# A change to a kernel

A Trainium2 kernel in raw Bass. Each change is traced through the code before it is run; then its result is given, and at the end why.

## The inputs

From the reference program:

~~~python
D_MODEL = 2048
BATCH = 1
SEQ = 256
DEPTH = 2
N_MIXERS = 2
N_S5 = (DEPTH + 1) // 2
N_DSA = DEPTH // 2
S5_GROUP = 16
S5_GROUPS = D_MODEL // S5_GROUP
S5_STATE = 64
DT_MIN = 0.001
DT_MAX = 0.1
N_HEADS = 16
HEAD_DIM = D_MODEL // N_HEADS
IDX_HEADS = 16
IDX_DIM = 64
TOPK_MAX = 256
Q_BLOCK = 128
ROPE_THETA = 10000.0
DSA_IN = 3 * D_MODEL + IDX_HEADS * IDX_DIM + IDX_HEADS + IDX_DIM
D_FF = ((8 * D_MODEL // 3 + 255) // 256) * 256
ALPHA = (2.0 * DEPTH) ** 0.25
BETA = (8.0 * DEPTH) ** -0.25
LN_EPS = 1e-5
kernel_name = "hybrid_s5_dsa_deepnorm_adaln"
_drawn_inputs = setup_inputs
def setup_inputs(seed: int = 0) -> dict:
    key = jax.random.key(seed)
    ks = jax.random.split(key, 24)
    f32 = jnp.float32
    D = D_MODEL
    def nrm(k, shape, scale):
        return jax.random.normal(k, shape, f32) * scale
    x = nrm(ks[0], (BATCH, SEQ, D), 1.0)
    c = nrm(ks[1], (BATCH, D), 1.0)
    positions = (jax.random.randint(ks[2], (BATCH, 1), 0, 4096) + jnp.arange(SEQ)[None, :]).astype(jnp.int32)
    ada_w = nrm(ks[3], (DEPTH, D, 6 * D), 0.1 * D ** -0.5)
    ada_b = nrm(ks[4], (DEPTH, 6 * D), 0.01)
    ln_g = 1.0 + nrm(ks[5], (DEPTH, 2, D), 0.02)
    ln_b = nrm(ks[6], (DEPTH, 2, D), 0.02)
    s5_in_w = nrm(ks[7], (N_S5, D, D), D ** -0.5)
    n_idx = jnp.arange(S5_STATE, dtype=f32)
    s5_a_re = -0.5 * jnp.exp(nrm(ks[8], (N_S5, S5_GROUPS, S5_STATE), 0.05))
    s5_a_im = math.pi * n_idx + nrm(ks[9], (N_S5, S5_GROUPS, S5_STATE), 0.05)
    s5_log_dt = jax.random.uniform(ks[10], (N_S5, S5_GROUPS), f32, math.log(DT_MIN), math.log(DT_MAX))
    s5_b_re = nrm(ks[11], (N_S5, S5_GROUPS, S5_STATE, S5_GROUP), (2 * S5_GROUP) ** -0.5)
    s5_b_im = nrm(ks[12], (N_S5, S5_GROUPS, S5_STATE, S5_GROUP), (2 * S5_GROUP) ** -0.5)
    s5_c_re = nrm(ks[13], (N_S5, S5_GROUPS, S5_GROUP, S5_STATE), S5_STATE ** -0.5)
    s5_c_im = nrm(ks[14], (N_S5, S5_GROUPS, S5_GROUP, S5_STATE), S5_STATE ** -0.5)
    s5_d = nrm(ks[15], (N_S5, D), 1.0)
    s5_glu_w = nrm(ks[16], (N_S5, D, 2 * D), D ** -0.5)
    s5_glu_w = s5_glu_w.at[:, :, :D].multiply(BETA)
    s5_glu_b = nrm(ks[17], (N_S5, 2 * D), 0.01)
    dsa_in_w = nrm(ks[18], (N_DSA, D, DSA_IN), D ** -0.5)
    dsa_out_w = nrm(ks[19], (N_DSA, D, D), BETA * D ** -0.5)
    ffn_w_in = nrm(ks[20], (DEPTH, D, 2 * D_FF), D ** -0.5)
    ffn_w_out = nrm(ks[21], (DEPTH, D_FF, D), BETA * D_FF ** -0.5)
    return {"x": x, "c": c, "positions": positions, "ada_w": ada_w, "ada_b": ada_b,
            "ln_g": ln_g, "ln_b": ln_b, "s5_in_w": s5_in_w, "s5_a_re": s5_a_re, "s5_a_im": s5_a_im,
            "s5_log_dt": s5_log_dt, "s5_b_re": s5_b_re, "s5_b_im": s5_b_im, "s5_c_re": s5_c_re,
            "s5_c_im": s5_c_im, "s5_d": s5_d, "s5_glu_w": s5_glu_w, "s5_glu_b": s5_glu_b,
            "dsa_in_w": dsa_in_w, "dsa_out_w": dsa_out_w, "ffn_w_in": ffn_w_in, "ffn_w_out": ffn_w_out}
def setup_inputs(seed=0):
    import zlib
    import numpy as np
    out = dict(_drawn_inputs(seed))
    spreads = {}
    factors = {'ada_b': 4.95,
     's5_a_re': 64.0,
     's5_a_im': 36.584,
     's5_log_dt': 37.856,
     's5_b_re': 48.496,
     's5_b_im': 51.208,
     's5_c_re': 49.584,
     's5_c_im': 49.576,
     's5_glu_b': 8.0}
    for name, (base, spread) in spreads.items():
        noise = np.random.default_rng([zlib.crc32(name.encode()), seed]).standard_normal(out[name].shape)
        drawn = base * np.exp(spread * noise) if base else spread * noise
        out[name] = __import__('jax').numpy.asarray(drawn.astype(out[name].dtype))
    for name, factor in factors.items():
        out[name] = (out[name] * factor).astype(out[name].dtype)
    return out
~~~

## The kernel

This version passes the check below. Parts that the changes do not touch are left out, as marked.

~~~python
from contextlib import ExitStack
import numpy as np
import concourse.bass as bass
from concourse import mybir
F32 = mybir.dt.float32
F32R = mybir.dt.float32r
I32 = mybir.dt.int32
ALU = mybir.AluOpType
ACT = mybir.ActivationFunctionType
AXX = mybir.AxisListType.X
ds = bass.ds
P = 128
SEQ = 256
TOK = SEQ // P
D = 2048
KT = D // P
# ... lines 17 to 29 left out
NB = 512
UK = 2
KEY_K = 8
KEY_W = IDX_HEADS + IDX_DIM
RING = 4
CW = 1024
HALVES = D // CW
AW = 512
AU = D // P
VUNITS = HALVES * AU
FRONT = 2 * VUNITS
# ... lines 41 to 49 stand in the diff
          (5 * G, 1, 3 * D, None, 6 * KT), (7 * G, 1, 5 * D, 1, None)]
CHUNKS = SEQ // 2
HALF = CHUNKS // 2
LEAD = 16
PIECES = ((0, 0), (1, 0), (0, HALF), (1, HALF))
PAIRS = GROUPS // 2
TWO_PI = 6.283185307179586
# ... lines 57 to 65 left out
    for at, dim in ((0, HD), (HD // 2, IDX_DIM)):
# ... lines 67 to 75 left out
def build(nc, x, c, positions, ada_w, ada_b, ln_g, ln_b, s5_in_w, s5_a_re, s5_a_im, s5_log_dt, s5_b_re, s5_b_im,
          s5_c_re, s5_c_im, s5_d, s5_glu_w, s5_glu_b, dsa_in_w, dsa_out_w, ffn_w_in, ffn_w_out, consts, out):
    ctx = ExitStack()
    with ctx:
        K = 1024
# ... lines 81 to 85 left out
        for name, size in (("xz", 16 * K), ("aT_hi", 16 * K), ("aT_lo", 16 * K), ("w_raw", 16 * K), ("w_hi", 16 * K),
                           ("w_lo", 16 * K), ("hT_hi", 16 * K), ("hT_lo", 16 * K), ("growA", 8 * K), ("growB", 8 * K),
                           ("ada_raw", 16 * K), ("ada_acc", 4 * K), ("brow", 4 * K), ("lnrow", 8 * K), ("stgA", 4 * K),
                           ("stgB", 4 * K), ("uT", 16 * K), ("ident", 512), ("ones", 512), ("parT", 512),
                           ("sin", 768), ("cos", 768), ("modcol", 768), ("phase", 3 * K), ("small", 768),
                           ("more", 8 * K)):
# ... lines 92 to 94 left out
        def at(name, where, shape, dtype=F32, plus=0):
            return nc.alloc_sbuf_tensor_at(name, shape, dtype, offset=base + MAP[where] + plus)
        xz = at("xz", "xz", [P, TOK, D])
        hT_hi = at("hT_hi", "hT_hi", [P, KT, SEQ], F32R)
        hT_lo = at("hT_lo", "hT_lo", [P, KT, SEQ], F32R)
        aT_hi = at("aT_hi", "aT_hi", [P, KT, SEQ], F32R)
        aT_lo = at("aT_lo", "aT_lo", [P, KT, SEQ], F32R)
        w_raw = at("w_raw", "w_raw", [P, RING, UK, NB])
# ... lines 103 to 105 left out
        w_lo_more = at("w_lo_more", "ada_raw", [P, RING, UK, NB], F32R)
        last_row = at("last_row", "hT_hi", [P, 4, 2, NB])
        grow = at("grow", "growA", [P, 2 * D])
        ada_raw = at("ada_raw", "ada_raw", [P, ARING, AW])
        ada_acc = at("ada_acc", "ada_acc", [P, 2, AW])
        brow = at("brow", "brow", [P, AW])
# ... lines 112 to 118 stand in the diff
        early_acc = at("early_acc", "uT", [P, EARLY, AW], plus=12 * K)
        Ddiag = at("Ddiag", "more", [P, KT, P])
        gate_row = at("gate_row", "stgB", [P, NB])
        gate_bias = at("gate_bias", "stgB", [P, NB], plus=2 * K)
        lnrow = at("lnrow", "lnrow", [P, 2, 2, NB])
        glub = at("glub", "lnrow", [P, 2, NB])
        stg = [at("stgA", "stgA", [P, TOK, NB]), at("stgB", "stgB", [P, TOK, NB])]
# ... lines 126 to 132 left out
        dcol = at("dcol", "small", [P, KT], plus=64)
        scol = at("scol", "small", [P, KT], plus=128)
        bcol = at("bcol", "small", [P, KT], plus=192)
        stats = at("stats", "small", [P, TOK, 4, 6], plus=256)
        mv = at("mv", "small", [P, TOK, 2], plus=448)
        rstd = at("rstd", "small", [P, TOK, 2], plus=480)
        wic = at("wic", "small", [P, TOK, IDX_HEADS], plus=512)
        soft = at("soft", "small", [P, 4, 4], plus=640)
        uT = at("uT", "uT", [P, KT, SEQ])
        glu_raw = [at(f"glu_raw{n}", ("aT_hi", "aT_lo")[n % 4 // 2], [P, UK, NB], plus=n // 4 * 8 * K + n % 2 * 4 * K)
                   for n in range(KT // UK)]
        st = at("st", "w_hi", [P, CHUNKS, 2, 4, 2, 8])
        Btab = [[at(f"B{d}_{ri}_tab", w, [P, KT, P], plus=ri * 8 * K) for ri in range(2)] for d, w in ((0, "aT_hi"), (1, "aT_lo"))]
        Ctab = [[at(f"C{d}_{ri}_tab", "growB", [P, KT, P], plus=(2 * d + ri) * 8 * K) for ri in range(2)] for d in range(2)]
        K0 = at("K0", "lnrow", [P, KT, P])
        prod = at("prod", "phase", [P, 2, 2, 4, 2, 8])
        tmp = at("tmp", "phase", [P, 2, 4, 2, 8], plus=1024)
        square = at("square", "phase", [P, 3, PAIRS])
        lam1 = at("lam1", "phase", [P, 2, PAIRS], plus=1536)
        lam4 = at("lam4", "phase", [P, 2, 2, 4, 2, 8], plus=2048)
        Bnat = [at("Bnat_re", "w_hi", [P, STATE, GSIZE]), at("Bnat_im", "w_hi", [P, STATE, GSIZE], plus=4 * K)]
        Cnat = [at("Cnat_re", "w_hi", [P, KT, STATE], plus=8 * K), at("Cnat_im", "w_hi", [P, KT, STATE], plus=12 * K)]
        Bbar = [at("Bbar_re", "w_lo", [P, GSIZE, 2, STATE]), at("Bbar_im", "w_lo", [P, GSIZE, 2, STATE], plus=8 * K)]
        Btmp = [at("Btmp0", "aT_hi", [P, STATE, GSIZE]), at("Btmp1", "aT_hi", [P, STATE, GSIZE], plus=4 * K)]
        Bdiag = [at("Bdiag_re", "hT_hi", [P, PAIRS, 2, GSIZE]), at("Bdiag_im", "hT_hi", [P, PAIRS, 2, GSIZE], plus=8 * K)]
        Cmask = [at("Cmask_re", "hT_lo", [P, KT, 2, STATE]), at("Cmask_im", "hT_lo", [P, KT, 2, STATE], plus=8 * K)]
        BLdiag = [at("BLdiag_re", "w_lo", [P, PAIRS, 2, GSIZE]), at("BLdiag_im", "w_lo", [P, PAIRS, 2, GSIZE], plus=8 * K)]
        wide_tmp = [at("wide_tmp0", "w_hi", [P, PAIRS, 2 * GSIZE]), at("wide_tmp1", "w_hi", [P, PAIRS, 2 * GSIZE], plus=8 * K)]
        scratch = [0]
        def pre(name, shape, dtype=F32):
            t = at(name, "uT", shape, dtype, plus=scratch[0])
# ... lines 164 to 174 left out
        staged = [at(f"staged{n}", "uT", [P, 4, SEQ], plus=scratch[0] + n * 4 * K) for n in range(2)]
# ... lines 176 to 194 left out
        assert scratch[0] <= 16 * K
# ... lines 196 to 198 left out
        kiT = at("kiT", "phase", [P, SEQ], plus=2048)
# ... lines 200 to 202 left out
        score = at("score", "stgA", [P, 2, SEQ])
        relu = at("relu", "stgA", [P, 2, SEQ], plus=2 * K)
        off = at("off", "stgB", [P, TOK, SEQ], plus=2 * K)
        best = at("best", "small", [P, 8], plus=704)
        picked = at("picked", "small", [P, AW // P], plus=736)
        logit = at("logit", "stgA", [P, 4, SEQ])
        probT = at("probT", "stgB", [P, 2, SEQ])
        prob = [at("prob0", "stgB", [P, SEQ], plus=2 * K), at("prob1", "stgB", [P, SEQ], plus=3 * K),
                at("prob2", "phase", [P, SEQ], plus=2 * K), at("prob3", "sin", [P, SEQ])]
# ... lines 212 to 216 left out
        def sem(name):
            return ctx.enter_context(nc.semaphore(name))
        w_landed = [sem(f"w_landed{n}") for n in range(RING)]
        w_hi_ready, w_lo_ready, w_used = sem("w_hi_ready"), sem("w_lo_ready"), sem("w_used")
        raw_landed = [sem(f"raw_landed{n}") for n in range(KT // UK)]
        ada_landed = [sem(f"ada_landed{n}") for n in range(ARING)]
# ... lines 223 to 229 stand in the diff
        T_full, T_hi, T_free = sem("T_full"), sem("T_hi"), sem("T_free")
        rope_ready, rows_landed, row_used = sem("rope_ready"), [sem("rows_landed0"), sem("rows_landed1")], sem("row_used")
        glub_landed, sigmoid_done = sem("glub_landed"), sem("sigmoid_done")
        xn_ready, scale_ready, h_hi, h_ready = sem("xn_ready"), sem("scale_ready"), sem("h_hi"), sem("h_ready")
        var_ready, std_ready = sem("var_ready"), sem("std_ready")
        gained, half_full, last_landed = sem("gained"), sem("half_full"), sem("last_landed")
        dve = sem("dve")
        const_ready, constants = sem("const_ready"), sem("constants")
        x_landed, in_landed, b_landed, cm_landed = sem("x_landed"), sem("in_landed"), sem("b_landed"), sem("cm_landed")
        pe_prep, act_prep, dve_prep = sem("pe_prep"), sem("act_prep"), sem("dve_prep")
        lam_ready, lam_turned, lam_spread, cmask_ready = sem("lam_ready"), sem("lam_turned"), sem("lam_spread"), sem("cmask_ready")
        c_turned, c_stored, bbar_ready, bbar_turned = sem("c_turned"), sem("c_stored"), sem("bbar_ready"), sem("bbar_turned")
        bdiag_ready, b_turned, b_stored = sem("bdiag_ready"), sem("b_turned"), sem("b_stored")
        scaled_ready, scaled_turned, scaled_stored = sem("scaled_ready"), sem("scaled_turned"), sem("scaled_stored")
        pair_full, pair_masked, c_scaled = sem("pair_full"), sem("pair_masked"), sem("c_scaled")
        part_free, part_added = [sem("part_free0"), sem("part_free1")], sem("part_added")
        bu_full, bu_read_act, bu_read_dve = sem("bu_full"), sem("bu_read_act"), sem("bu_read_dve")
        rec, y_full, gelu_done, g_hi, s5_done = (
            sem("rec"), sem("y_full"), sem("gelu_done"), sem("g_hi"), sem("s5_done"))
        diag_ready, x_scaled = sem("diag_ready"), sem("x_scaled")
        gbias_landed, gate_ready, gate_full, gate_done = sem("gbias_landed"), sem("gate_ready"), sem("gate_full"), sem("gate_done")
        idx_full, idx_relu, idx_read = sem("idx_full"), sem("idx_relu"), sem("idx_read")
        key_raw, key_turned = sem("key_raw"), sem("key_turned")
        lg_read = sem("lg_read")
        lg_full, lg_ready, exp_done, p_ready, pT_full, pT_ready, o_full, o_hi, o_ready = (
            sem("lg_full"), sem("lg_ready"), sem("exp_done"), sem("p_ready"), sem("pT_full"), sem("pT_ready"),
            sem("o_full"), sem("o_hi"), sem("o_ready"))
        out_ready, out_landed = sem("out_ready"), sem("out_landed")
        class Run:
            def __init__(self, kind, n, w, col, row=0, units=KT // UK, layer=0, part=0, ada=(), dense=None, before=None):
                self.kind, self.n, self.w, self.row, self.units = kind, n, w, row, units
                self.col = col
                self.step = 2 * NB if col[1] - col[0] == NB else NB
                self.layer, self.part, self.before = layer, part, before
                self.ada, self.dense = list(ada), dense
# ... lines 265 to 271 stand in the diff
        for layer in range(DEPTH):
            if layer == 1:
                runs += [Run("rope", 4, dsa_in_w[0], (0, NB), layer=1, dense=(22, 3, 4, 19), before="ln"),
                         Run("idx", 1, dsa_in_w[0], (3 * D, 3 * D + NB), layer=1, ada=[(0, 1, 25)]),
                         Run("ki", 1, dsa_in_w[0], (3 * D + IDX_HEADS * IDX_DIM, 0), units=KT // KEY_K, layer=1),
                         Run("v", 2, dsa_in_w[0], (2 * D, 2 * D + NB), layer=1, dense=(26, 1, 6, 0)),
# ... lines 278 to 285 stand in the diff
                         Run("z", 2, ffn_w_out[layer], (0, NB), row=done * NB, units=2 * n, layer=layer, part=part,
                             ada=z_ada, dense=(21, 1, 13, 0) if (layer, part) == (0, 2) else None)]
                done += n
        attn_out_chunks = 27
        attn_out = next(r for r in runs if r.before == "attention")
        key_run = next(r for r in runs if r.kind == "ki")
        idx_run = next(r for r in runs if r.kind == "idx")
# ... lines 293 to 296 left out
        for r in runs:
            r.h0 = hs
            r.norm = norms
            if r.before in ("x", "ln"):
                r.hturn = turn
                turn += 4 if r.before == "x" else 4 * TOK
                hs += 4 if r.before == "x" else 4 * TOK
                norms += r.before == "ln"
# ... lines 305 to 315 left out
        def splits_last(r):
            return r is runs[-1] or runs[runs.index(r) + 1].before == "ln"
# ... lines 318 to 321 left out
        def split(r, i, s):
            return (s == 1 and i == r.n - 1 and splits_last(r)) or (s == 0 and i == 0 and r.before == "ln")
# ... lines 324 to 350 left out
        def filled_to(r):
            return r.unit + r.n * r.per if r is s5_in or splits_last(r) else UNITS
        def chunk_of(r, i):
            return next((q + i - a for a, b, q in r.ada if a <= i < b), None)
        def streamed(q):
            return next(e for e in reversed(STREAM) if e[0] <= q)
        def not_gates(q):
            return sum(streamed(k)[3] is None for k in range(q))
        def ada_at(n, per):
            return [k for k in range(AU) if 1 + k * (per - 5) // AU == n]
        def ada_spread(r, i, n):
            c0, count, free, start = r.dense
            total = r.n * r.per - free - start
            return [divmod(e, AU) for e in range(count * AU) if start + e * total // (count * AU) == i * r.per + n]
        def ada_units(r, i, n):
            if r.dense:
                return [(r.dense[0] + c, k) for c, k in ada_spread(r, i, n)]
            q = chunk_of(r, i)
            return [(q, k) for k in ada_at(n, r.per)] if q is not None else []
        def ada_ended(r, i, n, later):
            if r.dense:
                at_ = i * r.per + n - later
                return [r.dense[0] + c for c, k in ada_spread(r, 0, at_) if k == AU - 1] if at_ >= 0 else []
            q = chunk_of(r, i)
            return [q] if q is not None and n == r.per - 5 + later else []
        def col_place(a):
            if a < FRONT:
                half, n = divmod(a, VUNITS)
                return n % 2, n // 2, half
# ... lines 380 to 387 stand in the diff
        placed += [(0, k + 4, s) for k, s in closing_early]
        placed += [(1, k, s) for s in range(2) for k in range(4, 8)]
        col_slots += [m % STATE_RING for m in range(COLS - FRONT)]
        def col_slot(a):
            return col_slots[a], 16 * col_slots[:a + 1].count(col_slots[a])
        def col_tile(a):
            n = col_slot(a)[0]
            return col_raw[0][:, n] if n < RING else col_raw[n // 2 - 1][:, n % 2]
        def col_tenant(a):
            return max((b for b in range(a) if col_slots[b] == col_slots[a]), default=-1)
        def glu_after(n):
            return max(a for a in range(COLS) if col_slots[a] == n) + 1
        def ada_tile(q, k):
            if q < EARLY:
# ... lines 402 to 404 left out
        def ada_sum(q):
            return early_acc[:, q] if q < EARLY else ada_acc[:, q % 2]
# ... lines 407 to 426 left out
        def closing(r, i):
            if i:
                return r, i - 1
            before = runs.index(r) - 1
            return None if r.before or before < 0 else (runs[before], runs[before].n - 1)
# ... lines 432 to 436 left out
        def closes(r):
            return r is runs[-1] or bool(runs[runs.index(r) + 1].before)
        def product(r, i, s):
            if r is s5_in:
# ... lines 441 to 446 left out
        def _(sp):
            sp.dma_start(cst[:], consts).then_inc(in_landed, 16)
            sp.dma_start(cdn[0:KT], c.rearrange("b (t p) -> (b t) p", p=P)).then_inc(in_landed, 16)
            sp.dma_start(cdn[KT:2 * KT], s5_d.rearrange("b (t p) -> (b t) p", p=P)).then_inc(in_landed, 16)
            sp.dma_start(parn[0:64], ln_g.rearrange("i j (t p) -> (i j t) p", p=P)).then_inc(in_landed, 16)
            sp.dma_start(parn[64:128], ln_b.rearrange("i j (t p) -> (i j t) p", p=P)).then_inc(in_landed, 16)
            sp.dma_start(a_re[:], s5_a_re[0]).then_inc(in_landed, 16)
            sp.dma_start(a_im[:], s5_a_im[0]).then_inc(in_landed, 16)
            sp.dma_start(ldt[:], s5_log_dt[0].rearrange("(g o) -> g o", o=1)).then_inc(in_landed, 16)
            for row, c0 in ((0, 0), (32, 3 * D)):
                for layer in range(DEPTH):
                    sp.dma_start(biasn[64 * layer + row:64 * layer + row + 32],
                                 ada_b[layer, c0:c0 + 2 * D].rearrange("(a p) -> a p", p=P)).then_inc(bias_landed, 16)
            sp.dma_start(pos_i[:], positions.rearrange("b (a p) -> p (b a)", p=P), allow_slow_non_contiguous=True).then_inc(in_landed, 16)
            def ada_unit(q, k):
                chunk0, layer, c0, _, _ = streamed(q)
                u = q * AU + k
                ring = 6 if q < EARLY else ARING
                if u == 4:
                    sp.wait_ge(h_ready, s5_in.h0 + 4)
                if u >= ring:
                    sp.wait_ge(ada_used, u - ring + 1)
                sp.dma_start(ada_tile(q, k),
                             ada_w[layer, k * P:(k + 1) * P, c0 + (q - chunk0) * AW:c0 + (q - chunk0 + 1) * AW]
                             ).then_inc(ada_landed[k % ARING], 16)
            def col_unit(a):
                v, k, half = col_place(a)
# ... lines 474 to 479 stand in the diff
                s, k = divmod(n, r.units)
                if r is s5_in:
                    i, k, s = placed[n]
                col = r.col[s] + i * r.step
                if r is key_run:
                    row = r.row + k * KEY_K * P
                    sp.dma_start(key_tile(w_raw[:, slot]),
# ... lines 487 to 489 left out
                row = r.row + k * UK * P
                sp.dma_start(w_raw[:, slot], r.w[row:row + UK * P, col:col + NB].rearrange("(k p) n -> p k n", p=P)
                             ).then_inc(w_landed[slot], 16)
            def raw_unit(k):
                row, col = k * UK * P, glu.col[0]
                sp.dma_start(glu_raw[k][:], glu.w[row:row + UK * P, col:col + NB].rearrange("(k p) n -> p k n", p=P)
# ... lines 496 to 502 stand in the diff
                        sp.dma_start(Cnat[ri][:], src[0].rearrange("(t g) q n -> (g q) t n", g=8)).then_inc(cm_landed, 16)
                if a == X_AT:
# ... lines 505 to 515 stand in the diff
                        if q_ + k == 0:
                            sp.wait_ge(col_used, FRONT)
                        ada_unit(q_, k)
            for r in runs:
                if r is glu:
                    for a in range(FRONT, COLS):
                        m = a - FRONT
                        if m < RING:
                            sp.wait_ge(w_lo_ready, glu.unit - RING + m + 1)
                        elif m == RING:
                            sp.wait_ge(ada_used, EARLY * AU)
                        elif m == 6:
                            sp.wait_ge(T_full, s5_in.turn + 3)
                        col_unit(a)
                    sp.wait_ge(bu_full, 8)
                for i in range(r.n if r is not s5_in else 0):
                    q = chunk_of(r, i)
                    for n in range(r.per):
# ... lines 534 to 536 left out
                        elif r is glu and i == 0 and n < r.units + RING:
                            sp.wait_ge(col_used, glu_after(n - r.units))
                        else:
                            sp.wait_ge(w_lo_ready, rounded(u - RING))
                        if not whole(r, i, n // r.units):
                            w_unit(r, i, n)
                        if r.dense and i * r.per + n >= 2:
                            for q_, k in ada_units(r, 0, i * r.per + n - 2):
                                if r is glu and (q_, k) == (EARLY, 0):
                                    sp.wait_ge(y_full, len(PIECES))
                                if r.before == "ln" and (q_, k) == (r.dense[0], 0):
                                    sp.wait_ge(w_used, product(r, 0, 0))
                                ada_unit(q_, k)
                        if q is not None:
                            if i == 1 and n == 0 and r.before == "ln":
                                sp.wait_ge(w_used, product(r, 0, 0))
# ... lines 553 to 555 left out
            for n in range(4 * TOK):
                t, chunk = divmod(n, 4)
                sp.wait_ge(out_ready, n + 1)
                sp.dma_start(out.rearrange("b (a p) d -> p (b a) d", p=P)[:, t, chunk * NB:(chunk + 1) * NB],
                             xz[:, t, chunk * NB:(chunk + 1) * NB]).then_inc(out_landed, 16)
            sp.wait_ge(out_landed, 16 * 4 * TOK)
        @block.gpsimd
        def _(pool):
# ... lines 564 to 570 left out
            def load_brow(q):
                chunk0, layer, c0, gate, _ = streamed(q)
# ... lines 573 to 577 left out
                pool.dma_start(brow[:], ada_b[layer:layer + 1, c0:c0 + AW].to_broadcast([P, AW])).then_inc(brow_landed, 16)
# ... lines 579 to 585 left out
            for r in runs:
                if r.before == "ln":
# ... lines 588 to 593 left out
                if r is glu:
                    pool.wait_ge(col_used, FRONT + 1)
# ... lines 596 to 605 left out
                if r.dense and r is not glu:
                    for q in range(r.dense[0], r.dense[0] + r.dense[1]):
                        load_brow(q)
                    continue
                if not r.ada and r is not glu:
# ... lines 611 to 619 left out
                if r is glu:
                    for q in range(r.dense[0], r.dense[0] + r.dense[1]):
# ... lines 622 to 629 left out
        def _(act):
            sent = [0]
            def hi_unit(u):
                act.wait_ge(w_landed[u % RING], ((rounded(u) - 1) // RING + 1) * 16)
                if tenants[u] >= 0:
                    act.wait_ge(w_used, tenants[u] + 1)
                elif slots[u] >= RING:
                    act.wait_ge(s5_done, 8)
                if key_run.unit <= u < key_run.unit + key_run.per:
                    nc.scalar.activation(key_flat(high(u)), key_flat(w_raw[:, u % RING]), ACT.Copy).then_inc(w_hi_ready, 1)
                else:
                    nc.scalar.activation(high(u), w_raw[:, u % RING], ACT.Copy).then_inc(w_hi_ready, 1)
                sent[0] = u + 1
            def hi_to(place, most, end):
                for u in ready_at(sent[0], place, most, end):
                    hi_unit(u)
# ... lines 646 to 676 left out
            def read_row(half):
                act.wait_ge(col_used, (half + 1) * VUNITS)
                nc.scalar.activation(front_row[:, half], M[:, 0], ACT.Copy).then_inc(rows_read, 1)
            def make_h(g):
                act.wait_ge(scale_ready, g // 2 + 1)
                act.wait_ge(T_full, s5_in.hturn + g + 1)
                if g >= 2:
                    act.wait_ge(h_ready, s5_in.h0 + g - 1)
                for j in range(4):
                    k = 4 * g + j
                    ins = nc.scalar.activation(staged[g % 2][:, j], T[:].rearrange("p a (b t) -> p (a b) t", t=SEQ)[:, j],
                                               ACT.Identity, scale=scol[:, k:k + 1], bias=bcol[:, k:k + 1])
                ins.then_inc(T_free, 1)
            def h_high(g):
                act.wait_ge(T_free, s5_in.hturn + g + 1)
                nc.scalar.activation(hT_hi[:, 4 * g:4 * g + 4], staged[g % 2][:], ACT.Copy).then_inc(h_hi, 1)
# ... lines 693 to 698 left out
                stored(Btab[0], n, b_turned, b_stored)
            for n in range(8):
                stored(Btab[1], n, scaled_turned, scaled_stored)
            read_row(0)
            make_h(0)
            act.wait_ge(pair_full, 4)
# ... lines 705 to 713 stand in the diff
            def half_h(r, t, g):
                if t + g == 0:
                    act.wait_ge(scale_ready, r.norm + 3)
                act.wait_ge(T_full, r.hturn + 4 * t + g + 1)
                if g >= 2:
                    act.wait_ge(h_ready, r.h0 + 4 * t + g - 1)
# ... lines 720 to 726 left out
                nc.scalar.activation(hT_hi[:, 4 * g:4 * g + 4, t * P:(t + 1) * P], h32, ACT.Copy).then_inc(h_hi, 1)
            def across(r):
# ... lines 729 to 737 left out
                hi_unit(u)
                std(new.norm, 0)
                hi_unit(u + 1)
                half_h(new, 0, 0)
                hi_unit(u + 2)
                half_h(new, 0, 1)
                hi_unit(u + 3)
                half_h(new, 0, 2)
                hi_unit(u + 4)
                half_h(new, 0, 3)
                hi_unit(u + 5)
                std(new.norm, 1)
                hi_unit(u + 6)
                half_h(new, 1, 0)
                hi_unit(u + 7)
# ... lines 753 to 772 left out
            def s5():
# ... lines 774 to 783 left out
                act.wait_ge(col_used, COLS)
# ... lines 785 to 788 left out
                for n in range(RING):
                    hi_unit(glu.unit + glu.units + n)
# ... lines 791 to 802 left out
            def attention():
                A = TOK * HEADS
                for a in range(A + 3):
# ... lines 806 to 817 left out
                    if a >= 6 and a % 4 == 2:
# ... lines 819 to 821 left out
                        nc.scalar.activation(hT_hi[:, h:h + 4, t * P:(t + 1) * P],
# ... lines 823 to 839 left out
            def turned(r, i, s):
                if r.kind == "u":
                    if i + s == 2:
                        act.wait_ge(chunk_summed, EARLY)
# ... lines 844 to 859 left out
            for r in runs:
                if r.before == "s5":
                    s5()
                elif r.before == "attention":
                    attention()
                if r is s5_in:
                    for n in range(len(placed)):
                        if n in (6, 8):
                            act.wait_ge(w_used, n)
                            s = (n - 6) // 2
# ... lines 870 to 881 stand in the diff
                            skip_diagonals(0)
                for i in range(r.n if r is not s5_in else 0):
                    u = r.unit + i * r.per
                    last = closing(r, i)
                    for n in range(r.per):
                        if split(r, i, n // r.units):
# ... lines 888 to 902 left out
                elif closes(r):
                    finish(r, r.n - 1, r.blocks - 1)
                    turned(r, r.n - 1, r.blocks - 1)
                    if r is s5_in:
                        skip_diagonals(1)
        @block.vector
        def _(vec):
# ... lines 910 to 916 left out
            def lo_unit(u):
                vec.wait_ge(w_hi_ready, rounded(u))
                if key_run.unit <= u < key_run.unit + key_run.per:
                    V.tensor_tensor(key_flat(low(u)), key_flat(w_raw[:, u % RING]), key_flat(high(u)).bitcast(F32), ALU.subtract
                                    ).then_inc(w_lo_ready, 1)
                else:
                    V.tensor_tensor(low(u), w_raw[:, u % RING], high(u).bitcast(F32), ALU.subtract).then_inc(w_lo_ready, 1)
                sent[0] = u + 1
            def lo_to(place, most, end):
                for u in ready_at(sent[0], place, most, end):
                    lo_unit(u)
            def ada_unit(q, k):
# ... lines 929 to 938 left out
                if k == AU - 1 and q >= EARLY:
# ... lines 940 to 944 left out
            def store_chunk(q):
# ... lines 946 to 952 left out
                else:
                    c = column + (q - chunk0) * (AW // P)
                    if q >= EARLY:
# ... lines 956 to 958 left out
                    V.tensor_tensor(modcol[:, c:c + AW // P], modcol[:, c:c + AW // P],
                                    picked[:] if q >= EARLY else M[:, 1, 0:AW // P], ALU.add
# ... lines 961 to 966 left out
            def front_columns(half):
                vec.wait_ge(rows_turned, half + 1)
                turned = M[:, 1].rearrange("p (b j r) -> p j b r", b=4, r=32)[:, :, :, 0]
                at_ = slice(half * KT // 2, (half + 1) * KT // 2)
                for v, c in ((0, KT), (1, 0)):
                    col = modcol[:, c + half * KT // 2:c + (half + 1) * KT // 2].rearrange("p (j b) -> p j b", b=4)
                    V.tensor_tensor(col, col, turned[:, 2 * v:2 * v + 2], ALU.add).then_inc(cols_added, 1)
                vec.wait_ge(cols_added, 2 * half + 2)
                V.tensor_scalar(scol[:, at_], modcol[:, KT + half * KT // 2:KT + (half + 1) * KT // 2], 1.0, None, ALU.add)
                V.tensor_copy(bcol[:, at_], modcol[:, half * KT // 2:(half + 1) * KT // 2]).then_inc(scale_ready, 1)
# ... lines 977 to 989 left out
            for part in (C1, C2, C3):
                link(V.scalar_tensor_tensor(out=ang[:], in0=turns[:], scalar=-part, in1=ang[:], op0=ALU.mult, op1=ALU.add))
# ... lines 992 to 1066 left out
            def masked(n):
                vec.wait_ge(pair_full, n + 1)
# ... lines 1069 to 1071 left out
            times_lam(pairs(BLdiag[0], True), pairs(BLdiag[1], True), [pairs(b, True) for b in Bdiag], True, scaled_ready, masked)
            front_columns(0)
            def make_scale(r):
                at_ = (2 * r.layer + (r.kind == "ff")) * 2 * KT
# ... lines 1076 to 1085 left out
            def normalise(t, g):
                part = xz[:, t, g * NB:(g + 1) * NB]
                V.tensor_scalar(part, part, mv[:, t, 0:1], rstd[:, t, 1:2], ALU.subtract, ALU.mult).then_inc(xn_ready, 1)
            def h_low(g):
                vec.wait_ge(h_hi, s5_in.h0 + g + 1)
                V.tensor_tensor(hT_lo[:, 4 * g:4 * g + 4].rearrange("p a t -> p (a t)"),
                                staged[g % 2][:].rearrange("p a t -> p (a t)"),
                                hT_hi[:, 4 * g:4 * g + 4].rearrange("p a t -> p (a t)").bitcast(F32), ALU.subtract
                                ).then_inc(h_ready, 1)
            def half_lo(r, t, g):
                vec.wait_ge(h_hi, r.h0 + 4 * t + g + 1)
                tok = slice(t * P, (t + 1) * P)
                V.tensor_tensor(hT_lo[:, 4 * g:4 * g + 4, tok], stg[g % 2][:, t].rearrange("p (b t) -> p b t", t=P),
                                hT_hi[:, 4 * g:4 * g + 4, tok].bitcast(F32), ALU.subtract).then_inc(h_ready, 1)
            def half_finish(r, norm, t):
# ... lines 1101 to 1114 left out
                part = xz[:, t, D - NB:D]
# ... lines 1116 to 1122 left out
            def ending(t):
                vec.wait_ge(last_landed, 16 * 8)
                for chunk in range(4):
                    part = xz[:, t, chunk * NB:(chunk + 1) * NB]
# ... lines 1127 to 1129 left out
                for chunk in range(4):
                    part = xz[:, t, chunk * NB:(chunk + 1) * NB]
# ... lines 1132 to 1177 left out
            def affine(norm, chunk, scale):
                vec.wait_ge(rows_landed[chunk % 2], 32 * (2 * norm + chunk // 2 + 1))
                part = xz[:, :, chunk * NB:(chunk + 1) * NB]
# ... lines 1181 to 1191 left out
            def states(slot):
                now, before = streams(slot), streams(slot - 1) if slot else []
                for j, (h, f) in enumerate(now):
                    c = slot + 1 - LEAD * h
                    if c > 1:
                        vec.wait_ge(rec, 6 * (slot - 1) + (5 + j if len(before) and before[j] == (h, f) else 6))
# ... lines 1198 to 1215 left out
            def s5():
# ... lines 1217 to 1223 left out
                for slot in range(CHUNKS - 1 + LEAD):
# ... lines 1225 to 1227 left out
                    if slot == 66:
                        vec.wait_ge(col_used, 3 * VUNITS)
# ... lines 1230 to 1233 left out
                for n in range(RING):
                    lo_unit(glu.unit + glu.units + n)
# ... lines 1236 to 1317 left out
            def attention():
                vec.wait_ge(T_full, attn_out.turn)
                A = TOK * HEADS
                def o_lo(g):
                    t, h = divmod(4 * g, HEADS)
                    vec.wait_ge(o_hi, g + 1)
                    V.tensor_tensor(hT_lo[:, h:h + 4, t * P:(t + 1) * P], M[:, g % 2].rearrange("p (h t) -> p h t", t=P),
                                    hT_hi[:, h:h + 4, t * P:(t + 1) * P].bitcast(F32), ALU.subtract).then_inc(o_ready, 1)
# ... lines 1326 to 1353 left out
            def finish(r, i, s):
                full = r.use[s] + i + 1
                if r.kind == "z":
# ... lines 1357 to 1363 left out
                    if r.part == 2:
# ... lines 1365 to 1401 left out
            for r in runs:
                if r.before == "s5":
                    s5()
                elif r.before == "attention":
                    attention()
                if r is s5_in:
# ... lines 1408 to 1422 stand in the diff
                            store_chunk(c)
                for i in range(r.n if r is not s5_in else 0):
                    u = r.unit + i * r.per
                    last = closing(r, i)
                    for n in range(r.per):
                        if split(r, i, n // r.units):
# ... lines 1429 to 1434 left out
                        if r.before == "ln" and i == 0 and n in (9, 11, 13, 15):
# ... lines 1436 to 1450 left out
                elif closes(r):
# ... lines 1452 to 1454 left out
        def _(pe):
# ... lines 1456 to 1466 left out
            def sum_chunk(q):
                if q:
                    pe.wait_ge(chunk_stored, q)
                if q in (0, EARLY):
                    pe.wait_ge(cols_added, 5 if q else 4)
                if q >= EARLY:
                    pe.wait_ge(acc_split, q - EARLY + 1)
# ... lines 1474 to 1480 left out
            def col_units(first, end):
                for a in range(first, end, HALVES):
                    v, k, _ = col_place(a)
                    if a < FRONT:
                        if a == VUNITS:
                            pe.wait_ge(rows_read, 1)
                        for w in range(2):
                            pe.wait_ge(col_landed[col_slot(a + w)[0]], col_slot(a + w)[1])
                        for w in range(2):
# ... lines 1490 to 1493 left out
                            ins.then_inc(col_used, 1)
# ... lines 1495 to 1497 left out
                    for half in range(HALVES):
                        pe.wait_ge(col_landed[col_slot(a + half)[0]], col_slot(a + half)[1])
                    for half in range(HALVES):
# ... lines 1501 to 1504 left out
                        ins.then_inc(col_used, 1)
# ... lines 1506 to 1552 left out
            def in_pair(n):
# ... lines 1554 to 1560 left out
                ins.then_inc(pair_full, 1)
# ... lines 1562 to 1586 left out
            pe.wait_ge(scaled_ready, 1)
# ... lines 1588 to 1590 left out
            pe.wait_ge(scaled_ready, 2)
# ... lines 1592 to 1595 left out
            turn_x(s5_in, 0)
            col_units(30, VUNITS)
            turn_row(0, M[:, 1], front_row[:, 0])
            col_units(VUNITS, VUNITS + 2)
            turn_x(s5_in, 1)
            col_units(VUNITS + 2, MIXED)
            def projection():
                r = s5_in
# ... lines 1604 to 1617 stand in the diff
                    if n in (8, 9):
                        pe.wait_ge(part_free[s], 1)
                    if i == 1 and k == 4:
                        pe.wait_ge(ps_free[s], 1)
                    pe.wait_ge(w_lo_ready, n + 1)
                    hi, lo = operands(r, i, s, k)
# ... lines 1624 to 1629 left out
            def inputs(n):
                pe.wait_ge(T_free, s5_in.turn + min(4, n // 2 + 1 if n != 1 else 4))
                if n == 1:
                    pe.wait_ge(chunk_stored, EARLY)
                if n < 2:
                    for s in range(2):
                        pe.wait_ge(ps_free[s], s5_in.n)
# ... lines 1637 to 1681 left out
            def s5():
                at_ = [FRONT]
# ... lines 1684 to 1804 left out
            def operands(r, i, s, k, t=None):
                if r.kind == "z" and r.before is None:
# ... lines 1807 to 1811 left out
                elif r.before == "attention":
                    pe.wait_ge(o_ready, (TOK - 1) * HEADS // 4 + k // 2 + 1)
                elif r.before == "x":
                    pe.wait_ge(h_ready, r.h0 + k // 2 + 1)
                elif r.before == "ln":
                    pe.wait_ge(h_ready, r.h0 + 4 * (TOK - 1 if t is None else t) + k // 2 + 1)
                return hT_hi, hT_lo
# ... lines 1819 to 1826 left out
            def across(r):
# ... lines 1828 to 1830 left out
                for t in range(TOK):
                    for k in range(r.units):
                        if t == 0:
                            pe.wait_ge(w_lo_ready, rounded(u + k))
                        elif new and k >= 4:
# ... lines 1836 to 1917 left out
~~~

## The check

Each version is built for the chip and then run in the instruction-level simulator with its race detector on. The run must end, and the outputs must be finite and agree with the reference within bounds. A version can fail by a data race, a semaphore race, a deadlock, NaN or inf, wrong values, a read of memory that it has not written, or a refusal by the build. The simulator fills memory that was never written with NaN and refuses most reads of bytes that still belong to an earlier tile.

## Change 1, to the kernel above

~~~diff
--- before.py
+++ after.py
@@ -41,9 +41,9 @@
 COLS = 4 * VUNITS
 CRING = 8
 X_AT = 28
-MIXED = FRONT - 24
+MIXED = FRONT - 28
 STATE_RING = 7
-EARLY = 2
+EARLY = 1
 ARING = 8
 G = D // AW
 STREAM = [(0, 0, 3 * D, None, 2 * KT), (G, 0, 5 * D, 1, None), (2 * G, 1, 2 * D, 0, None), (3 * G, 1, 0, None, 4 * KT),
@@ -112,7 +112,8 @@
         acc_hi = at("acc_hi", "brow", [P, AW], F32R, plus=2 * K)
         diagonal = at("diagonal", "brow", [P, AW // P, P], plus=2 * K)
         acc_lo = [at(f"acc_lo{n}", "ada_acc", [P, AW], F32R, plus=n * 2 * K) for n in range(2)]
-        col_raw = [at("col_raw0", "w_raw", [P, 4, CW]), at("col_raw1", "growA", [P, 2, CW]), at("col_raw2", "stgA", [P, 2, CW])]
+        col_raw = [at("col_raw0", "w_raw", [P, 4, CW]), at("col_raw1", "growA", [P, 2, CW]), at("col_raw2", "stgA", [P, 2, CW]),
+                   at("col_raw3", "hT_hi", [P, 2, CW], plus=8 * K), at("col_raw4", "hT_lo", [P, 2, CW], plus=8 * K)]
         late_row = at("late_row", "stgB", [P, NB])
         early_raw = [at("early_raw0", "growA", [P, 4, AW]), at("early_raw1", "uT", [P, 2, AW], plus=8 * K)]
         partial = at("partial", "more", [P, 2, TOK, NB])
@@ -223,7 +224,7 @@
         acc_split = sem("acc_split")
         ada_used, brow_landed, chunk_summed, chunk_stored = (sem("ada_used"), sem("brow_landed"), sem("chunk_summed"),
                                                           sem("chunk_stored"))
-        col_landed = [sem(f"col_landed{n}") for n in range(CRING)]
+        col_landed = [sem(f"col_landed{n}") for n in range(CRING + 4)]
         rows_read, rows_turned, cols_added = sem("rows_read"), sem("rows_turned"), sem("cols_added")
         col_used, bias_landed, bias_ready = sem("col_used"), sem("bias_landed"), sem("bias_ready")
         ps_free = [sem("psA_free"), sem("psB_free")]
@@ -265,7 +266,7 @@
                 self.blocks = 1 if kind == "ki" else 2
                 self.per = self.blocks * units
                 self.width = IDX_HEADS + IDX_DIM if kind == "ki" else NB
-        s5_in = Run("u", 2, s5_in_w[0], (0, NB), dense=(0, EARLY, 4, 16), before="x")
+        s5_in = Run("u", 2, s5_in_w[0], (0, NB), dense=(0, EARLY, 5, 16), before="x")
         glu = Run("glu", 4, s5_glu_w[0], (D, 0), dense=(EARLY, 3, 13, 9), before="s5")
         runs = [s5_in, glu]
         parts = [4, 4, 3]
@@ -278,8 +279,8 @@
                          Run("z", 2, dsa_out_w[0], (0, NB), layer=1, part=2, ada=[(0, 1, 27)], before="attention")]
             done = 0
             for part, n in enumerate(parts):
-                ada = [[[(1, 4, 5)], [], []], [[(1, 4, 28)], [], []]][layer][part]
-                dense = [[None, (10, 5, 5, 0), (17, 4, 5, 0)], [None, None, None]][layer][part]
+                ada = [[[], [], []], [[(1, 4, 28)], [], []]][layer][part]
+                dense = [[(4, 4, 5, 17), (10, 5, 5, 0), (17, 4, 5, 0)], [None, None, None]][layer][part]
                 z_ada = [[[(0, 2, 8)], [(0, 2, 15)], []], [[(0, 1, 31)], [], []]][layer][part]
                 runs += [Run("ff", n, ffn_w_in[layer], (done * NB, D_FF + done * NB), layer=layer, part=part, ada=ada,
                              dense=dense, before="ln" if part == 0 else None),
@@ -380,8 +381,9 @@
             v, n = divmod(a, VUNITS)
             k, half = divmod(n, HALVES)
             return v, k, half
-        col_slots = [a % CRING if a < MIXED else CRING // 2 + a % (CRING // 2) for a in range(FRONT)]
-        beside = (0, 2, 2, 2, 2, 2, 2, 2, 2, 2, 2, 2, 2, 0, 0, 0)
+        col_slots = [a % CRING if a < VUNITS else CRING // 2 + a % CRING for a in range(FRONT)]
+        beside = (2, 4, 2, 2, 2, 4, 2, 2, 4, 2, 2)
+        queued = (2, 4) + beside[1:]
         closing_early = [(0, 0), (0, 1), (1, 0), (1, 1), (2, 0), (3, 0), (2, 1), (3, 1)]
         placed = [(1, k, s) for k, s in closing_early]
         placed += [(0, k, s) for k in range(4) for s in range(2)]
@@ -474,6 +476,9 @@
                 c0 = (D, 0, 2 * D, 4 * D, 3 * D)[v] + half * CW
                 if col_tenant(a) >= 0:
                     sp.wait_ge(col_used, col_tenant(a) + 1)
+                elif col_slot(a)[0] == CRING:
+                    sp.wait_ge(pair_full, 4)
+                    sp.wait_ge(scaled_ready, 2)
                 sp.dma_start(col_tile(a), ada_w[0, k * P:(k + 1) * P, c0:c0 + CW]).then_inc(col_landed[col_slot(a)[0]], 16)
             def w_unit(r, i, n):
                 slot = (r.unit + i * r.per + n) % RING
@@ -496,7 +501,7 @@
                              ).then_inc(raw_landed[k], 16)
             sp.dma_start(Bnat[0][:], s5_b_re[0]).then_inc(b_landed, 16)
             sp.dma_start(Bnat[1][:], s5_b_im[0]).then_inc(b_landed, 16)
-            for a in range(MIXED):
+            for a in range(VUNITS):
                 col_unit(a)
                 if a == 3:
                     for ri, src in ((0, s5_c_re), (1, s5_c_im)):
@@ -505,11 +510,11 @@
                     sp.dma_start(xz[:], x.rearrange("b (a p) d -> p (b a) d", p=P)).then_inc(x_landed, 16)
             for n in range(len(placed)):
                 if n < RING:
-                    sp.wait_ge(col_used, MIXED - CRING + n + 1)
+                    sp.wait_ge(col_used, VUNITS - CRING + n + 1)
                 else:
                     sp.wait_ge(w_lo_ready, n - RING + 1)
                 w_unit(s5_in, 0, n)
-                for a in range(MIXED + sum(beside[:max(0, n - 1)]), MIXED + sum(beside[:n])):
+                for a in range(VUNITS + sum(queued[:n]), VUNITS + sum(queued[:n + 1])):
                     col_unit(a)
                 if n >= 2:
                     for q_, k in ada_units(s5_in, 0, n - 2):
@@ -705,9 +710,9 @@
             act.wait_ge(scaled_ready, 2)
             h_high(0)
             hi_unit(0)
+            hi_unit(1)
             make_h(1)
             h_high(1)
-            hi_unit(1)
             def std(norm, t):
                 act.wait_ge(var_ready, TOK * norm + t + 1)
                 nc.scalar.activation(rstd[:, t, 1:2], rstd[:, t, 0:1], ACT.Sqrt).then_inc(std_ready, 1)
@@ -870,12 +875,12 @@
                             nc.scalar.activation(partial[:, s], PS[s][:], ACT.Copy).then_inc(part_free[s], 1)
                         if n in (product(r, 0, 0), product(r, 0, 1)):
                             finish(r, 0, n // product(r, 0, 1))
+                        if n == 11:
+                            read_row(1)
                         hi_to(n, 2, filled_to(r))
-                        if n == 13:
-                            read_row(1)
-                        if n in (14, 15):
-                            make_h(n - 12)
-                            h_high(n - 12)
+                        if n in (12, 14):
+                            make_h(n // 2 - 4)
+                            h_high(n // 2 - 4)
                         if n in (25, 27, 31):
                             turned(r, *((0, 0), (0, 1), (1, 0))[(n - 25) // 2 if n < 31 else 2])
                         if n == 30:
@@ -1408,15 +1413,16 @@
                     h_low(0)
                     vec.wait_ge(scaled_turned, 8)
                     lo_unit(0)
+                    lo_unit(1)
                     h_low(1)
                     for n in range(len(placed)):
                         if n == product(r, 1, 0):
                             finish(r, 1, 0)
+                        if n == 12:
+                            front_columns(1)
                         lo_to(n, 2, filled_to(r))
-                        if n == 14:
-                            front_columns(1)
-                        if n in (15, 16):
-                            h_low(n - 13)
+                        if n in (13, 15):
+                            h_low((n - 9) // 2)
                         for c, kk in ada_units(r, 0, n):
                             ada_unit(c, kk)
                         for c in ada_ended(r, 0, n, 4):
@@ -1604,14 +1610,14 @@
                 pe.wait_ge(pair_masked, 4)
                 pe.wait_ge(scaled_stored, 8)
                 for n, (i, k, s) in enumerate(placed):
-                    if 0 < n < len(beside):
+                    if 0 < n <= len(beside):
                         col_units(MIXED + sum(beside[:n - 1]), MIXED + sum(beside[:n]))
                     if n == 2:
                         turn_x(r, 2)
-                    if n == 14:
+                    if n == 12:
                         pe.wait_ge(cols_added, 2)
                         turn_row(1, M[:, 1], front_row[:, 1])
-                    if n == 15:
+                    if n == 14:
                         turn_x(r, 3)
                     if n in (25, 27, 31):
                         turn(r, *((0, 0), (0, 1), (1, 0))[(n - 25) // 2 if n < 31 else 2])
~~~

### Trace

1. Hunks in order.
 - Constants: MIXED 40→36, EARLY 2→1.
 - `col_raw` gains two 8 KiB tiles, at `hT_hi`+8K and `hT_lo`+8K.
 - `col_landed` grows from 8 to 12 semaphores.
 - `s5_in` dense becomes (0,1,5,16). Layer 0 ff part 0 trades `ada=[(1,4,5)]` for dense (4,4,5,17).
 - `col_slots`, `beside` and the new `queued` change.
 - `col_unit` gains waits on `pair_full` and `scaled_ready`.
 - SP's front loop ends at VUNITS and the rest follows `queued`.
 - ACT: `hi_unit(1)` earlier, `read_row(1)` at n=11, `make_h`/`h_high` 2 and 3 at n=12 and 14.
 - DVE: `lo_unit(1)` earlier, `front_columns(1)` at 12, `h_low` 2 and 3 at 13 and 15.
 - PE: `turn_row(1)` at 12, `turn_x(3)` at 14.

2. Slots. VUNITS=32, FRONT=64. For a<32 the slot is a%8; from 32 it is 4+a%8, so 4..11. `col_tile` gives `col_raw[n//2-1]`: slots 8,9 → index 3, slots 10,11 → index 4, both present. Each slot is 1024 fp32 = 4 KiB, so two fill the upper 8 KiB of a 16 KiB tensor exactly. `col_landed` has index 11. In bounds.

3. Counts. `queued`=(2,4,4,2,2,2,4,2,2,4,2,2) sums to 32, so SP goes 32..64. `beside` sums to 28, so PE goes 36..64. SP ends after n=0,1,2,...,11: 34,38,42,44,46,48,52,54,56,60,62,64. PE ends at n=1,...,11: 38,42,44,46,48,52,54,56,60,62,64. Inside its loop PE never needs a column that SP issues later than the same n. The PE guard `0 < n <= len(beside)` reaches n=11, the last entry.

4. Column ring cycle? SP at n=2 loads a=40,41, tenants 32,33, done before PE's loop. At n=4, a=44,45 wait for `col_used` 38, given at PE n=1. At n=6, a=48..51 wait for 44, given at PE n=3. At n=9, a=56..59 wait for 52, PE n=6. At n=11, a=62,63 wait for 56, PE n=8. Each lies at least two products behind, and SP has already issued those weights. No cycle.

5. Weight slots 0..3 alias `col_raw0`. Their last front tenants are a=24..27. SP waits for `VUNITS - CRING + n + 1` = 25..28. Exact, and no column from 32 on uses slots 0..3.

6. New writes into hT. The bytes held `Bdiag` and `Cmask`. Slots 8..11 have no tenant at first; a=36 has slot 8 == CRING and waits for `pair_full` 4 and `scaled_ready` 2. Slots 9..11 follow on SP's own queue, whose wait already passed. PE's pair products are done at 4; DVE's last `times_lam`, reading `Bdiag`, is done at `scaled_ready` 2. ACT's `h_high(0)` overwrites the same tensor after the same two waits. Could another engine still read `Cmask`? The lines that scale C are left out; nothing printed shows such a reader after these signals.

7. Does this wait deadlock? SP blocks within n=1, after `w_unit(0)`, `w_unit(1)` and a=34,35. x was requested at a=28. The pair products and `times_lam` need only earlier loads. The early `hi_unit(1)` needs weight 1, already issued before the block. It clears.

8. Upper hT leaving the column role. Group 2 is tiles 8..11 (bytes 8K..12K), group 3 is 12K..16K. `h_high(2)` at ACT n=12 follows `read_row(1)` at n=11, which waits for `col_used` 64, so every column read is over. `h_low(2)` waits for `h_hi`, behind the same point. PE first reads k≥4 at n=16, since `placed` holds k<4 for n=0..15, and waits for `h_ready` 3. No overlap.

9. Chain around n=11 and 12. PE n=11 issues columns 62,63 before waiting for `w_lo_ready` 12. To get there it needs unit 10 rounded and split. ACT stands in `read_row(1)` before `hi_to(11)`, so units 0..10 must be sent by `hi_to(10)`. `ready_at` is left out; two are sent before the loop and up to two per trip, and the argument place must at least cover its own unit. DVE stands in `front_columns(1)` before `lo_to(12)`, needing `rows_turned` 2; PE gives it at n=12 after product 11, unit 11, covered likewise. ACT can send 11 after its read. No cycle is shown by the printed lines.

10. T. PE `turn_x(2)` at n=2; ACT `make_h(2)` at 12 waits for `scale_ready` 2 and frees T; PE `turn_x(3)` at 14; `make_h(3)` at 14 waits for `h_ready` 2, given before DVE's loop. DVE `h_low(3)` at 15 precedes early accumulation at 16.

11. Early `hi_unit(1)`/`lo_unit(1)`. They write `w_hi` and `w_lo` over `wide_tmp` and `BLdiag`. ACT is past `scaled_ready` 2, DVE past `scaled_turned` 8. Closed.

12. Early ada. total=32-5-16=11, events at 16+e*11//16: 16,16,17,18,18,...,25,26. SP issues two trips later. u=4 issues at n=20 after `h_ready` 4, given at DVE n=15. u=15 issues at n=28 with `ada_used` 10 (event 9 at DVE n=22). Chunk 0 ends at 26 and is stored at n=30, within 32. `inputs(1)` waits for `chunk_stored` 1. The last read of `early_raw1` is u=11 at DVE n=23, before `turned(1,0)` at 31 writes uT 8K..12K. `early_acc` is 2 KiB at uT+12K, guarded by `chunk_summed` EARLY=1.

13. Does moving a chunk lose one? u takes 0, glu 1..3, ff part 0 4..7, z 8,9. Contiguous; G=4 makes 1..3 the remaining 3D columns, still before ff. Chunks 4..7 are all gate; formerly 4 was stored in glu. ff part 0: total=64-22=42, last event 17+63*42//64=58, ended at 62<64. The first load issues at SP 19 after `w_used` of `product(r,0,0)`, which the old run waited for at index 16, so it is no more demanding. `w_lo_more` in `ada_raw` is thus released. rope already has dense with before="ln". The pool's `load_brow` covers 4..7.

14. `col_used` reuse in glu: m=4 waits for `ada_used` 16 = all early units, so growA is free. `acc_split` counts q-EARLY+1, consistent. The fifth `cols_added` is on a left-out line, so its producer is not settled here.

15. Forecast: no fault found. The riskiest access is the column DMA into the upper halves of `hT_hi`/`hT_lo`, closed at entry by the `CRING` waits and at exit by `read_row(1)`'s `col_used` 64. Residual risk is the hidden `ready_at` lookahead and hidden readers of `Cmask`. A pass is expected.

Verdict before the run: it passes the check (chance of passing: 77 in 100).

### Result

The version passed the check. It also gave the right result on a Trainium2 chip.

## Why change 1 passed

A near version deadlocked:

~~~text
DeadlockException: Deadlock detected!
simulate(): machine quiescent with 23 timeline(s) still parked — deadlock:
  core 0 I-13785: parked on SemWait { wait: SyncWait { sync_type: semaphore, id: 127, ant_name: Some("chunk_stored"), wait_mode: sem_ge_imm, wait_value: Some(1), wait_reg: None }, receive_overhead_ns: 12 }
  core 0 I-3046: parked on SemWait { wait: SyncWait { sync_type: semaphore, id: 143, ant_name: Some("col_used"), wait_mode: sem_ge_imm, wait_value: Some(65), wait_reg: None }, receive_overhead_ns: 8 }
[cut]
~~~

From that version to this one:

~~~diff
--- before.py
+++ after.py
@@ -267,5 +267,5 @@
                 self.per = self.blocks * units
                 self.width = IDX_HEADS + IDX_DIM if kind == "ki" else NB
-        s5_in = Run("u", 2, s5_in_w[0], (0, NB), dense=(0, EARLY, 3, 17), before="x")
+        s5_in = Run("u", 2, s5_in_w[0], (0, NB), dense=(0, EARLY, 5, 16), before="x")
         glu = Run("glu", 4, s5_glu_w[0], (D, 0), dense=(EARLY, 3, 13, 9), before="s5")
         runs = [s5_in, glu]
~~~

A tight place is storing the single early chunk. DVE's loop has 32 trips, n = 0..31. It stores on `ada_ended(r, 0, n, 4)`, four trips after the event with k = `AU - 1`.

`dense=(0, EARLY, 5, 16)` gives total = 32 - 5 - 16 = 11. The last event is 16 + 15*11//16 = 26, so `store_chunk(0)` runs at n = 30.

The near version's `(0, EARLY, 3, 17)` gives total 12 and a last event at 17 + 15*12//16 = 28. Its store would fall at n = 32, outside the loop, so chunk 0 is never stored. PE's `inputs(1)` then waits for ever on `pe.wait_ge(chunk_stored, EARLY)`. That matches the parked wait on `chunk_stored` with value 1. The wait on `col_used` for 65 likely follows from it: 65 is `FRONT + 1`, on which Pool waits, as SP does before it loads column 71 (tenant 64), and the columns past `FRONT` come in PE's later `s5`. The message names no engine.

The rule comes from the code: last event + 4 must be at most 31. The kernel before the change had 16 + 31*12//32 = 27 and stored at n = 31, the last trip.

The trace in hindsight. The forecast was right. Step 12 decided it: chunk 0 "ends at 26 and is stored at n=30, within 32", the margin that the near version lacks.

Step 5 is false in "no column from 32 on uses slots 0..3". Columns 64..67 take `m % STATE_RING` = 0..3; SP guards them with `w_lo_ready` at `glu.unit - RING + m + 1`.

Step 6 rested on left-out readers of `Cmask`, step 9 on the left-out `ready_at`, step 12 on the left-out part of `ada_tile`, and step 14 left the fifth `cols_added` open. The pass settles these for the simulator's check. The chip run shows a right result there, which does not by itself prove every order.

To carry over. When a change respaces work over a fixed loop whose completion is handled some trips later, recompute the last event plus that delay and check that it is still inside the loop, since a store that never runs leaves its waiter parked.
